# Two gated feed-forward layers around a gated-recurrence and pooling mixer

A Trainium2 kernel in raw Bass, and a series of changes to it. Each change is traced through the code, then its result is given.

The kernel runs a feed-forward layer, a mixer and a second feed-forward layer over 256 tokens, each with a pre-norm, a post-norm and a residual into `x`. Weights stream as 640 numbered halves: the sync block loads pairs into the four `raw` slots, the scalar block writes the rounded high part to `whi`, the vector block writes the remainder to `wlo`, and the tensor block forms three products of high and low parts from each weight tile into PSUM. The counters `raw_in`, `hi_ready`, `lo_ready` and `w_used` order this ring of four slots, with the scalar and vector blocks running three halves ahead of the tensor block. Between the weight halves of the mixer projection the blocks also carry out the recurrence by levels, the head norm and the pooling, ordered by counters such as `nat_ok`, `lev_ready`, `o_done` and `yrec_ok`. The pool block makes constants and inverse roots and loads the post-norm gains, the head-norm gain and the pooling weights.

## The inputs

The reference program's inputs, by name, type and shape:

~~~text
x: float32 [1, 256, 2048]
ffn1_pre_g: float32 [1, 2048]
ffn1_w_gate: float32 [1, 2048, 5632]
ffn1_w_up: float32 [1, 2048, 5632]
ffn1_w_down: float32 [1, 5632, 2048]
ffn1_post_g: float32 [1, 2048]
mix_pre_g: float32 [1, 2048]
w_in: float32 [1, 2048, 5120]
hgrn_lb_logits: float32 [2, 1024]
hgrn_g_norm: float32 [1, 128]
w_pool: float32 [1, 4, 256, 256]
pool_scale: float32 [1, 1024]
w_out: float32 [1, 2048, 2048]
mix_post_g: float32 [1, 2048]
ffn2_pre_g: float32 [1, 2048]
ffn2_w_gate: float32 [1, 2048, 5632]
ffn2_w_up: float32 [1, 2048, 5632]
ffn2_w_down: float32 [1, 5632, 2048]
ffn2_post_g: float32 [1, 2048]
~~~

## The kernel

This version passes the check below.

~~~python
import concourse.bass as bass
from concourse import mybir
from concourse.alu_op_type import AluOpType as ALU
from contextlib import ExitStack
P = 128
SEQ, D, FF = 256, 2048, 5632
TOK = SEQ // P
KC = D // P
FC = FF // P
NT = 512
FTILES = FF // NT
DN = D // NT
DH = D // 2
HEADS = DH // P
INTILES = 5 * DH // NT
WINDOWS = (2, 4, 8, 16)
WMAX = max(WINDOWS)
EPS = 1e-6
LEVELS = (1, 2, 4, 8, 16, 32, 64)
RAW = 4
RING = 4
AHEAD = RING - 1
U1 = 0
D1 = U1 + 16 * FTILES
IN = D1 + 2 * FC
OUT = IN + 8 * INTILES
U2 = OUT + 2 * KC
D2 = U2 + 16 * FTILES
END = D2 + 2 * FC
G_FFN1, G_MIX, G_FFN2, LB0, LB1, PSC = 0, 16, 32, 48, 56, 64
VROWS = 72
VEARLY = G_MIX
TB = (4, 5, 6)
JUNK = 7
def build(nc, x_d, g1pre_d, w1g_d, w1u_d, w1d_d, g1post_d, mixpre_d, win_d, lb_d, gnorm_d,
          wpool_d, psc_d, wout_d, mixpost_d, g2pre_d, w2g_d, w2u_d, w2d_d, g2post_d, out_d):
    f32 = mybir.dt.float32
    f32r = mybir.dt.float32r
    i32 = mybir.dt.int32
    ACT = mybir.ActivationFunctionType
    AX = mybir.AxisListType
    K = 1024
    base = (nc.sbuf_base + 63) // 64 * 64
    def at(name, kib, shape, dt=f32):
        return nc.alloc_sbuf_tensor_at(name, shape, dt, offset=base + int(kib * K))
    raw = at("raw", 0, [P, RAW, 2048])
    whi = at("whi", 32, [P, RING, 1024], f32r)
    wlo = at("wlo", 48, [P, RING, 1024], f32r)
    hT_hi = at("hT_hi", 64, [P, FC, SEQ], f32r)
    hT_lo = at("hT_lo", 108, [P, FC, SEQ], f32r)
    xT_hi = at("xT_hi", 152, [P, KC, SEQ], f32r)
    xT_lo = at("xT_lo", 168, [P, KC, SEQ], f32r)
    x = at("x", 184, [P, TOK, D])
    nat = at("nat", 200, [P, TOK, NT])
    ident = at("ident", 204, [P, P])
    vrow = at("vrow", 204.5, [P, P])
    vcol = at("vcol", 205, [P, VROWS])
    ss = at("ss", 205.5, [P, 6, TOK, DN])
    ms = at("ms", 205.75, [P, 6, TOK])
    rr = at("rr", 205.875, [P, 6, TOK])
    mhalf = at("mhalf", 206, [P, TOK * HEADS])
    lbt = at("lbt", 206.125, [P, 6, HEADS])
    hss = at("hss", 206.375, [P, TOK, HEADS])
    hms = at("hms", 206.5, [P, TOK, HEADS])
    hrr = at("hrr", 206.625, [P, TOK, HEADS])
    yg = at("yg", 152, [P, DN, TOK, NT])
    gpost = at("gpost", 168, [P, D])
    yT_hi = hT_hi
    yT_lo = hT_lo
    vrest = at("vrest", 64, [P, P])
    T = at("T", 64, [P, HEADS, SEQ])
    pooledT = at("pooledT", 64, [P, HEADS, SEQ])
    u_sb = at("u_sb", 72, [P, TOK, DH])
    qP = at("qP", 80, [P, HEADS, SEQ])
    osq = at("osq", 80, [P, TOK, DH])
    kR = at("kR", 88, [P, HEADS, SEQ])
    orn = at("orn", 88, [P, TOK, DH])
    v_sb = at("v_sb", 96, [P, TOK, DH])
    mask = at("mask", 104, [P, len(LEVELS), P])
    wp_sb = at("wp_sb", 108, [P, 8, 256])
    S = at("S", 124, [P, HEADS, 3 * P])
    sg = at("sg", 136, [P, TOK, DH])
    band = at("band", 144, [P, len(WINDOWS), SEQ + P])
    gn_sb = at("gn_sb", 150.5, [P, P])
    with ExitStack() as ctx:
        ps = [ctx.enter_context(nc.psum_tensor(f"ps{i}", [P, NT], f32)) for i in range(8)]
        def sem(name):
            return ctx.enter_context(nc.semaphore(name))
        raw_in = [sem(f"raw_in{i}") for i in range(RAW)]
        hi_ready, lo_ready = sem("hi_ready"), sem("lo_ready")
        w_used = sem("w_used")
        x_in = [sem(f"x_in{i}") for i in range(DN)]
        vec_in, vrest_in, gain_in, mixw_in = sem("vec_in"), sem("vrest_in"), sem("gain_in"), sem("mixw_in")
        ident_ok, consts_ok = sem("ident_ok"), sem("consts_ok")
        vcol_tr, vcol_ok = sem("vcol_tr"), sem("vcol_ok")
        silu_ok, h_ok = sem("silu_ok"), sem("h_ok")
        h_tr, h_hi, h_lo = sem("h_tr"), sem("h_hi"), sem("h_lo")
        y_done, y_free, y_sq = sem("y_done"), sem("y_free"), sem("y_sq")
        ms_ok, r_ok = sem("ms_ok"), sem("r_ok")
        xn_ok, x_sq = sem("xn_ok"), sem("x_sq")
        x_tr, x_hi, x_lo = sem("x_tr"), sem("x_hi"), sem("x_lo")
        dv, gp = sem("dv"), sem("gp")
        nat_ok, in_tr, in_ev, fk_ok = sem("nat_ok"), sem("in_tr"), sem("in_ev"), sem("fk_ok")
        lb_in, lb_exp = sem("lb_in"), sem("lb_exp")
        lev_ready, lev_done, s_last = sem("lev_ready"), sem("lev_done"), sem("s_last")
        o_done, o_sq, hms_ok, hr_ok, orn_ok = (sem(n) for n in ("o_done", "o_sq", "hms_ok", "hr_ok", "orn_ok"))
        pool_mm, pool_ev, wp_mm, yp_hi, yp_lo = (sem(n) for n in ("pool_mm", "pool_ev", "wp_mm", "yp_hi", "yp_lo"))
        yrec_ok, yr_tr, yr_hi, yr_lo = (sem(n) for n in ("yrec_ok", "yr_tr", "yr_hi", "yr_lo"))
        out_ok = sem("out_ok")
        block = ctx.enter_context(nc.Block())
        in_cols = [DH + NT * t for t in range(2)] + [NT * t for t in range(2)] + \
                  [2 * DH + NT * t for t in range(2)] + [4 * DH + NT * t for t in range(2)] + \
                  [3 * DH + NT * t for t in range(2)]
        out_kc = list(range(KC // 2, KC)) + list(range(KC // 2))
        def flat(ap):
            return ap.rearrange("p a b -> p (a b)")
        @block.sync
        def _(sp):
            def load(first_half, src, chunks, j=0):
                n = first_half // 2
                if not (isinstance(j, int) and first_half + 16 * j < 2 * RAW):
                    sp.wait_ge(lo_ready, j * 16 + (first_half - 2 * RAW + 2))
                dst = raw[:, n % RAW, :].rearrange("p (c f) -> p c f", c=chunks)
                sp.dma_start(dst, src).then_inc(raw_in[n % RAW], 16)
            def up_tile(b, j, wg, wu):
                for m, w in enumerate((wg, wu)):
                    rows = w[0].rearrange("(c p) f -> p c f", p=P)
                    for q in range(4):
                        if b == U1 and isinstance(j, int) and m == 0 and q:
                            load_x(q)
                        load(b + 8 * m + 2 * q, rows[:, 4 * q:4 * q + 4, bass.ds(j * NT, NT)], 4, j)
            def up(b, wg, wu):
                up_tile(b, 0, wg, wu)
                with sp.Fori(1, FTILES) as j:
                    up_tile(b, j, wg, wu)
            def down(b, w, order):
                rows = w[0].rearrange("(c p) n -> p c n", p=P)
                for i in range(2):
                    for n in range(0, len(order), 2):
                        load(b + len(order) * i + n, rows[:, order[n]:order[n] + 2, 1024 * i:1024 * (i + 1)], 2)
            xv = x_d[0].rearrange("(t p) d -> p t d", p=P)
            def load_x(n):
                cols = slice(n * NT, (n + 1) * NT)
                sp.dma_start(x[:, :, cols], xv[:, :, cols]).then_inc(x_in[n], 16)
            sp.dma_start(vrow[0:VEARLY, :], g1pre_d.rearrange("a (c p) -> (a c) p", p=P)).then_inc(vec_in, 16)
            load_x(0)
            up_tile(U1, 0, w1g_d, w1u_d)
            with sp.Fori(1, FTILES) as j:
                up_tile(U1, j, w1g_d, w1u_d)
            down(D1, w1d_d, list(range(FC)))
            rows = win_d[0].rearrange("(c p) f -> p c f", p=P)
            for t in range(INTILES):
                for q in range(4):
                    load(IN + 8 * t + 2 * q, rows[:, 4 * q:4 * q + 4, in_cols[t]:in_cols[t] + NT], 4)
            down(OUT, wout_d, out_kc)
            up(U2, w2g_d, w2u_d)
            down(D2, w2d_d, list(range(FC)))
            ov = out_d[0].rearrange("(t p) d -> p t d", p=P)
            for n in range(DN):
                sp.wait_ge(xn_ok, TOK * DN * 2 + TOK * (n + 1))
                sp.dma_start(ov[:, :, n * NT:(n + 1) * NT], x[:, :, n * NT:(n + 1) * NT]).then_inc(out_ok, 16)
            sp.wait_ge(out_ok, 16 * DN)
        @block.gpsimd
        def _(pool):
            count = [0]
            def link(ins):
                count[0] += 1
                ins.then_inc(gp, 1)
                pool.wait_ge(gp, count[0])
            link(nc.gpsimd.memset(ident[:], 0.0))
            nc.gpsimd.affine_select(out=ident[:], in_=ident[:], compare_op=ALU.not_equal, fill=1.0, base=0,
                                    pattern=[[-1, P]], channel_multiplier=1).then_inc(ident_ok, 1)
            link(nc.gpsimd.memset(mhalf[:], -0.5))
            def inv_root(k, half):
                pool.wait_ge(ms_ok, k + 1)
                ins = nc.gpsimd.tensor_tensor(rr[:, k, :], ms[:, k, :], mhalf[:, 0:TOK], ALU.pow)
                if half:
                    link(ins)
                    ins = nc.gpsimd.tensor_scalar(rr[:, k, :], rr[:, k, :], 0.5, None, ALU.mult)
                ins.then_inc(r_ok, 1)
            def load_gain(b, gain):
                pool.wait_ge(w_used, b)
                pool.dma_start(gpost[:], gain[0:1, :].broadcast_to([P, D])).then_inc(gain_in, 16)
            inv_root(0, False)
            load_gain(D1, g1post_d)
            inv_root(1, True)
            pool.wait_ge(w_used, IN)
            pool.dma_start(gn_sb[:], gnorm_d[0:1, :].broadcast_to([P, P])).then_inc(mixw_in, 16)
            pool.dma_start(wp_sb[:], wpool_d[0].rearrange("g (c p) d -> p (g c) d", p=P)).then_inc(mixw_in, 16)
            inv_root(2, False)
            for wi, w in enumerate(WINDOWS):
                link(nc.gpsimd.memset(band[:, wi, :], 1.0 / w))
                for t in range(w - 1):
                    link(nc.gpsimd.memset(band[:, wi, t:t + 1], 1.0 / (t + 1)))
                for c0, n in ((0, SEQ), (SEQ, P)):
                    b = band[:, wi, c0:c0 + n]
                    link(nc.gpsimd.affine_select(out=b, in_=b, compare_op=ALU.is_ge, fill=0.0, base=0,
                                                 pattern=[[1, n]], channel_multiplier=-1))
                    link(nc.gpsimd.affine_select(out=b, in_=b, compare_op=ALU.is_ge, fill=0.0, base=w - 1,
                                                 pattern=[[-1, n]], channel_multiplier=1))
                    link(nc.gpsimd.tensor_tensor(b[:, 0:P], b[:, 0:P], ident[:], ALU.subtract))
            for li, m in enumerate(LEVELS):
                link(nc.gpsimd.memset(mask[:, li, :], 1.0))
                n = P // (2 * m)
                for blk in range(2):
                    v = mask[:, li, 64 * blk:64 * blk + 64].rearrange("p (j m) -> p j m", m=m)
                    link(nc.gpsimd.affine_select(out=v, in_=v, compare_op=ALU.is_ge, fill=0.0, base=0,
                                                 pattern=[[-2 * m, n], [0, m]], channel_multiplier=1))
                    ins = nc.gpsimd.affine_select(out=v, in_=v, compare_op=ALU.is_ge, fill=0.0, base=m - 1,
                                                  pattern=[[2 * m, n], [0, m]], channel_multiplier=-1)
                    if li < len(LEVELS) - 1 or blk == 0:
                        link(ins)
            ins.then_inc(consts_ok, 1)
            pool.wait_ge(hms_ok, 1)
            nc.gpsimd.tensor_tensor(flat(hrr[:]), flat(hms[:]), mhalf[:], ALU.pow).then_inc(hr_ok, 1)
            load_gain(OUT, mixpost_d)
            inv_root(3, False)
            inv_root(4, False)
            load_gain(D2, g2post_d)
            inv_root(5, True)
        @block.scalar
        def _(act):
            def hi(g, j=0):
                if isinstance(j, int) and g + 16 * j >= END:
                    return
                act.wait_ge(raw_in[g // 2 % RAW], j * 32 + 16 * (g // 2 // RAW + 1))
                if not (isinstance(j, int) and g + 16 * j < RING):
                    act.wait_ge(w_used, j * 16 + (g - RING + 1))
                nc.scalar.activation(whi[:, g % RING, :], raw[:, g // 2 % RAW, 1024 * (g % 2):1024 * (g % 2 + 1)],
                                     ACT.Copy).then_inc(hi_ready, 1)
            squares = {x_sq: 0, y_sq: 0}
            before = []
            def square(dst, src, signal):
                if before:
                    act.wait_ge(*before[-1])
                squares[signal] += 1
                before.append((signal, squares[signal]))
                nc.scalar.activation(ps[JUNK][:], src, ACT.Square, accum_out=dst).then_inc(signal, 1)
            def x_hi_part(step, g0, s):
                act.wait_ge(x_tr, 8 * step + s + 1)
                for c in range(2):
                    k = 2 * s + c
                    ins = nc.scalar.activation(xT_hi[:, k, :], ps[TB[s % 3]][:, c * SEQ:(c + 1) * SEQ],
                                               ACT.Copy, scale=vcol[:, g0 + k:g0 + k + 1])
                ins.then_inc(x_hi, 1)
            def x_square(k, step, n):
                for t in range(TOK):
                    if step:
                        act.wait_ge(xn_ok, TOK * DN * (step - 1) + TOK * n + t + 1)
                    square(ss[:, k, t, n:n + 1], x[:, t, n * NT:(n + 1) * NT], x_sq)
            def hidden_hi(f, j):
                for c in range(2):
                    act.wait_ge(h_tr, j * 2 + (2 * FTILES * f + 1 + c))
                    nc.scalar.activation(flat(hT_hi[:, bass.ds(j * 4 + 2 * c, 2), :]), ps[4 + c][:],
                                         ACT.Copy).then_inc(h_hi, 1)
            def up_tile(b, j):
                f, k, step = (0, 0, 0) if b == U1 else (1, 4, 2)
                first = isinstance(j, int)
                for h in range(16):
                    if first and 6 <= h < 6 + DN:
                        x_square(k, step, h - 6)
                    if not first and h == 4:
                        hidden_hi(f, j - 1)
                    if h == (13 if first else 8):
                        act.wait_ge(w_used, j * 16 + (b + 8))
                        if first:
                            act.wait_ge(r_ok, k + 1)
                        for t in range(TOK):
                            nc.scalar.activation(nat[:, t, :], ps[t][:], ACT.Silu,
                                                 scale=rr[:, k, t:t + 1]).then_inc(silu_ok, 1)
                    hi(b + h + AHEAD, j)
                    if first and h < KC // 2 - 2:
                        x_hi_part(step, G_FFN2 if f else G_FFN1, h + 2)
            def up(b):
                up_tile(b, 0)
                with act.Fori(1, FTILES) as j:
                    up_tile(b, j)
                hidden_hi(0 if b == U1 else 1, FTILES - 1)
            def y_squares(k, d, b, i, n):
                if n:
                    act.wait_ge(w_used, b)
                else:
                    act.wait_ge(y_done, 2 * d + i + 1)
                for t in range(TOK):
                    square(ss[:, k, t, 2 * i + n:2 * i + n + 1], ps[2 * n + t][:], y_sq)
            def pair_end(k, d, b, i):
                y_squares(k, d, b, i, 0)
                y_squares(k, d, b, i, 1)
                hi(b + AHEAD - 1)
            def down(b, d, k):
                for i in range(2):
                    for h in range(FC - 1):
                        hi(b + FC * i + h + AHEAD)
                    pair_end(k, d, b + FC * (i + 1), i)
            for row, vec in ((G_MIX, mixpre_d), (G_FFN2, g2pre_d), (LB0, lb_d), (PSC, psc_d)):
                rows = vec.rearrange("a (c p) -> (a c) p", p=P)
                act.dma_start(vrest[row - VEARLY:row - VEARLY + rows.shape[0], :], rows).then_inc(vrest_in, 16)
            act.wait_ge(vcol_ok, 1)
            x_hi_part(0, G_FFN1, 0)
            x_hi_part(0, G_FFN1, 1)
            for g in range(AHEAD):
                hi(g)
            up(U1)
            down(D1, 0, 1)
            x_hi_part(1, G_MIX, 0)
            x_hi_part(1, G_MIX, 1)
            for p in range(8 * INTILES):
                t, h = p // 8, p % 8
                if 4 <= p < 4 + DN:
                    x_square(2, 1, p - 4)
                if p == 10:
                    act.wait_ge(lb_in, 1)
                    nc.scalar.activation(lbt[:, 0:2, :], lbt[:, 0:2, :], ACT.Exp).then_inc(lb_exp, 1)
                if 1 <= t <= 4 and h == 4:
                    act.wait_ge(in_tr, t)
                    dst, fn = (T, ACT.Sigmoid) if t <= 2 else (qP, ACT.Copy)
                    h0 = 4 * ((t - 1) % 2)
                    for c in range(2):
                        nc.scalar.activation(flat(dst[:, h0 + 2 * c:h0 + 2 * c + 2, :]), ps[4 + c][:],
                                             fn).then_inc(in_ev, 1)
                if p == 65:
                    act.wait_ge(lev_done, len(LEVELS) + 2)
                    for c in range(2):
                        nc.scalar.activation(S[:, 4 * c:4 * c + 4, 2 * P:3 * P],
                                             ps[6 + c][:].rearrange("p (h t) -> p h t", h=4),
                                             ACT.Copy).then_inc(s_last, 1)
                if p == 68:
                    act.wait_ge(o_done, 1)
                    for c in range(4):
                        nc.scalar.activation(osq[:, c // 2, NT * (c % 2):NT * (c % 2 + 1)], ps[4 + c][:],
                                             ACT.Square).then_inc(o_sq, 1)
                if p == 73:
                    act.wait_ge(pool_mm, 1)
                    for c in range(2):
                        nc.scalar.activation(flat(pooledT[:, 2 * c:2 * c + 2, :]), ps[4 + c][:],
                                             ACT.Copy).then_inc(pool_ev, 1)
                if p == 76:
                    act.wait_ge(wp_mm, 1)
                    for c in range(8):
                        ins = nc.scalar.activation(yT_hi[:, 8 + c, :], ps[4 + c // 2][:, SEQ * (c % 2):SEQ * (c % 2 + 1)],
                                                   ACT.Copy, scale=vcol[:, PSC + c:PSC + c + 1])
                        if c % 2:
                            ins.then_inc(yp_hi, 1)
                hi(IN + p + AHEAD)
                if p < KC // 2 - 2:
                    x_hi_part(1, G_MIX, p + 2)
                if h == 7:
                    act.wait_ge(w_used, IN + 8 * t + 8)
                    if t == 0:
                        act.wait_ge(r_ok, 3)
                    if 1 <= t <= 3:
                        act.wait_ge(in_tr, t)
                    dst = nat if t < 4 else (v_sb, u_sb, sg)[(t - 4) // 2]
                    c0 = 0 if t < 4 else NT * (t % 2)
                    for b in range(TOK):
                        nc.scalar.activation(dst[:, b, c0:c0 + NT], ps[2 * (t % 2) + b][:],
                                             ACT.Silu if t >= 8 else ACT.Copy,
                                             scale=rr[:, 2, b:b + 1]).then_inc(nat_ok, 1)
            for i in range(2):
                for h in range(KC):
                    if i == 0 and h in (0, 4):
                        act.wait_ge(yr_tr, h // 4 + 1)
                        for c in range(2):
                            nc.scalar.activation(flat(yT_hi[:, h + 2 * c:h + 2 * c + 2, :]), ps[4 + h // 2 + c][:],
                                                 ACT.Copy).then_inc(yr_hi, 1)
                    if h < KC - 1:
                        hi(OUT + KC * i + h + AHEAD)
                pair_end(3, 1, OUT + KC * (i + 1), i)
            x_hi_part(2, G_FFN2, 0)
            x_hi_part(2, G_FFN2, 1)
            up(U2)
            down(D2, 2, 5)
        @block.vector
        def _(dve):
            count = [0]
            V = nc.vector
            def link(ins):
                count[0] += 1
                ins.then_inc(dv, 1)
                dve.wait_ge(dv, count[0])
            def lo(g, j=0):
                if isinstance(j, int) and g + 16 * j >= END:
                    return
                dve.wait_ge(hi_ready, j * 16 + (g + 1))
                V.tensor_tensor(wlo[:, g % RING, :], raw[:, g // 2 % RAW, 1024 * (g % 2):1024 * (g % 2 + 1)],
                                whi[:, g % RING, :].bitcast(f32), ALU.subtract).then_inc(lo_ready, 1)
            def x_lo_part(step, g0, s):
                dve.wait_ge(x_hi, 8 * step + s + 1)
                for c in range(2):
                    k = 2 * s + c
                    ins = V.scalar_tensor_tensor(out=xT_lo[:, k, :], in0=ps[TB[s % 3]][:, c * SEQ:(c + 1) * SEQ],
                                                 scalar=vcol[:, g0 + k:g0 + k + 1], in1=xT_hi[:, k, :].bitcast(f32),
                                                 op0=ALU.mult, op1=ALU.subtract)
                ins.then_inc(x_lo, 1)
            def mean_square(k, signal, n):
                dve.wait_ge(signal, n)
                link(V.tensor_reduce(out=ms[:, k, :], in_=ss[:, k, :, :], op=ALU.add, axis=AX.X))
                V.tensor_scalar(ms[:, k, :], ms[:, k, :], 1.0 / D, EPS, ALU.mult, ALU.add).then_inc(ms_ok, 1)
            def hidden_lo(f, j):
                for c in range(2):
                    dve.wait_ge(h_hi, j * 2 + (2 * FTILES * f + 1 + c))
                    V.tensor_tensor(flat(hT_lo[:, bass.ds(j * 4 + 2 * c, 2), :]), ps[4 + c][:],
                                    flat(hT_hi[:, bass.ds(j * 4 + 2 * c, 2), :]).bitcast(f32),
                                    ALU.subtract).then_inc(h_lo, 1)
            def up_tile(b, j):
                f, k, step = (0, 0, 0) if b == U1 else (1, 4, 2)
                first = isinstance(j, int)
                for h in range(16):
                    if first and h == 11:
                        mean_square(k, x_sq, TOK * DN * (step + 1))
                    if not first and h == 4:
                        hidden_lo(f, j - 1)
                    lo(b + h + AHEAD, j)
                    if first:
                        x_after_half(step, 3, G_FFN2 if f else G_FFN1, h)
                dve.wait_ge(w_used, j * 16 + (b + 16))
                for t in range(TOK):
                    dve.wait_ge(silu_ok, j * 2 + (2 * FTILES * f + t + 1))
                    V.scalar_tensor_tensor(out=nat[:, t, :], in0=ps[2 + t][:], scalar=rr[:, k, t:t + 1],
                                           in1=nat[:, t, :], op0=ALU.mult, op1=ALU.mult).then_inc(h_ok, 1)
            def up(b):
                up_tile(b, 0)
                with dve.Fori(1, FTILES) as j:
                    up_tile(b, j)
                hidden_lo(0 if b == U1 else 1, FTILES - 1)
            def y_gain(d, i, tiles):
                for n, t in tiles:
                    dve.wait_ge(y_sq, 8 * d + 4 * i + 2 * n + t + 1)
                    c = 2 * i + n
                    V.tensor_tensor(yg[:, c, t, :], ps[2 * n + t][:], gpost[:, c * NT:(c + 1) * NT],
                                    ALU.mult).then_inc(y_free, 1)
            def pair_end(d, k, b, i, g0):
                y_gain(d, i, ((0, 0), (0, 1), (1, 0)))
                if i:
                    mean_square(k, y_sq, 8 * (d + 1))
                y_gain(d, i, ((1, 1),))
                if i:
                    residual(d, k, g0)
                lo(b + AHEAD - 1)
            def residual(d, k, g0):
                dve.wait_ge(r_ok, k + 1)
                dve.wait_ge(y_free, 12 * (d + 1))
                for n in range(2 if g0 is not None else DN):
                    residual_tile(k, n)
                if g0 is not None:
                    x_lo_part(d + 1, g0, 0)
                    x_lo_part(d + 1, g0, 1)
            def residual_tile(k, n):
                for t in range(TOK):
                    xt = x[:, t, n * NT:(n + 1) * NT]
                    V.scalar_tensor_tensor(out=xt, in0=yg[:, n, t, :], scalar=rr[:, k, t:t + 1], in1=xt,
                                           op0=ALU.mult, op1=ALU.add).then_inc(xn_ok, 1)
            def x_after_half(step, k, g0, h):
                if h < KC // 2 - 2:
                    x_lo_part(step, g0, h + 2)
                if step and h in (0, 2):
                    residual_tile(k, 2 + h // 2)
            def down(b, d, k, g0):
                dve.wait_ge(gain_in, 16 * (d + 1))
                for i in range(2):
                    for h in range(FC - 1):
                        lo(b + FC * i + h + AHEAD)
                    pair_end(d, k, b + FC * (i + 1), i, g0)
            dve.wait_ge(vcol_tr, 1)
            V.tensor_copy(vcol[:, 0:VEARLY], ps[0][:, 0:VEARLY]).then_inc(vcol_ok, 1)
            dve.wait_ge(vcol_ok, 1)
            x_lo_part(0, G_FFN1, 0)
            x_lo_part(0, G_FFN1, 1)
            for g in range(AHEAD):
                lo(g)
            dve.wait_ge(vcol_tr, 2)
            V.tensor_copy(vcol[:, VEARLY:VROWS], ps[3][:, 0:VROWS - VEARLY]).then_inc(vcol_ok, 1)
            up(U1)
            down(D1, 0, 1, G_MIX)
            def level_pairs(tensor, m):
                return flat(tensor[:]).rearrange("p (g two m) -> p g two m", two=2, m=m)
            def take_level(li):
                m = LEVELS[li]
                dve.wait_ge(lev_done, li + 2)
                for c in range(2):
                    for q in range(4):
                        h = 4 * c + q
                        dst = S[:, h, 0:SEQ].rearrange("p (g two m) -> p g two m", two=2, m=m)[:, :, 1, :]
                        msk = mask[:, li, :].rearrange("p (g m) -> p g m", m=m).bitcast(i32)
                        V.copy_predicated(dst, msk, ps[6 + c][:, P * q:P * (q + 1)].rearrange("p (g m) -> p g m", m=m))
            def next_level(li):
                m = LEVELS[li]
                q, k, f = level_pairs(qP, m), level_pairs(kR, m), level_pairs(T, m)
                n = 1024 // m
                whole = [f[:, :, side, m - 1:m].broadcast_to([P, n, m]) for side in range(2)]
                V.tensor_tensor(q[:, :, 1, :], q[:, :, 1, :], whole[0], ALU.mult)
                ins = V.tensor_tensor(k[:, :, 0, :], k[:, :, 0, :], whole[1], ALU.mult)
                if li < len(LEVELS) - 1:
                    link(ins)
                    ins = V.tensor_tensor(f[:, :, 1, m - 1:m], f[:, :, 1, m - 1:m], f[:, :, 0, m - 1:m], ALU.mult)
                link(ins)
            for p in range(8 * INTILES):
                t, h = p // 8, p % 8
                if p == 7:
                    l0, l1, tmp, lb, omlb, rec = (lbt[:, n, :] for n in range(6))
                    link(V.tensor_tensor(tmp, vcol[:, LB0:LB0 + 8], vcol[:, LB1:LB1 + 8], ALU.max))
                    V.tensor_tensor(l0, vcol[:, LB0:LB0 + 8], tmp, ALU.subtract)
                    V.tensor_tensor(l1, vcol[:, LB1:LB1 + 8], tmp, ALU.subtract).then_inc(lb_in, 1)
                if p == 8:
                    mean_square(2, x_sq, TOK * DN * 2)
                if p == 11:
                    dve.wait_ge(lb_exp, 1)
                    link(V.tensor_tensor(tmp, l0, l1, ALU.add))
                    link(V.reciprocal(rec, tmp))
                    link(V.tensor_tensor(lb, l0, rec, ALU.mult))
                    link(V.tensor_scalar(omlb, lb, -1.0, 1.0, ALU.mult, ALU.add))
                if t in (1, 2) and h == 5:
                    dve.wait_ge(in_ev, 2 * t)
                    h0 = 4 * (t - 1)
                    for hh in range(h0, h0 + 4):
                        ins = V.tensor_scalar(T[:, hh, :], T[:, hh, :], omlb[:, hh:hh + 1], lb[:, hh:hh + 1],
                                              ALU.mult, ALU.add)
                    link(ins)
                    V.tensor_scalar(flat(kR[:, h0:h0 + 4, :]), flat(T[:, h0:h0 + 4, :]), -1.0, 1.0,
                                    ALU.mult, ALU.add).then_inc(fk_ok, 1)
                if p == 40:
                    dve.wait_ge(lev_done, 1)
                    for c in range(4):
                        for q in range(2):
                            V.tensor_tensor(S[:, 2 * c + q, 0:SEQ].rearrange("p (b t) -> p b t", b=2),
                                            ps[4 + c][:, SEQ * q:SEQ * (q + 1)].rearrange("p (b t) -> p b t", b=2),
                                            ident[:].unsqueeze(1).broadcast_to([P, 2, P]), ALU.mult)
                    link(V.tensor_tensor(flat(qP[:]), flat(qP[:]), flat(T[:]), ALU.mult))
                    V.sem_inc(lev_ready, 1)
                    dve.wait_ge(consts_ok, 1)
                if p > 40 and (p - 40) % 3 == 0 and (p - 40) // 3 <= len(LEVELS):
                    li = (p - 40) // 3 - 1
                    take_level(li)
                    next_level(li)
                    V.sem_inc(lev_ready, 1)
                if p == 69:
                    dve.wait_ge(o_sq, 4)
                    link(V.tensor_reduce(out=hss[:], in_=osq[:].rearrange("p t (h v) -> p t h v", v=P),
                                         op=ALU.add, axis=AX.X))
                    V.tensor_scalar(hms[:], hss[:], 1.0 / P, EPS, ALU.mult, ALU.add).then_inc(hms_ok, 1)
                if p == 70:
                    dve.wait_ge(hr_ok, 1)
                    for c in range(4):
                        b, h0 = c // 2, 4 * (c % 2)
                        V.tensor_tensor(orn[:, b, P * h0:P * (h0 + 4)].rearrange("p (h v) -> p h v", v=P),
                                        ps[4 + c][:].rearrange("p (h v) -> p h v", v=P),
                                        hrr[:, b, h0:h0 + 4].unsqueeze(2).broadcast_to([P, 4, P]),
                                        ALU.mult).then_inc(orn_ok, 1)
                if p == 71:
                    dve.wait_ge(mixw_in, 32)
                    dve.wait_ge(orn_ok, 4)
                    o3 = orn[:].rearrange("p t (h v) -> p (t h) v", v=P)
                    link(V.tensor_tensor(o3, o3, gn_sb[:].unsqueeze(1).broadcast_to([P, 2 * HEADS, P]), ALU.mult))
                if p == 73:
                    dve.wait_ge(pool_mm, 1)
                    for c in range(2, 4):
                        V.tensor_copy(flat(pooledT[:, 2 * c:2 * c + 2, :]), ps[4 + c][:]).then_inc(pool_ev, 1)
                if p == 75:
                    dve.wait_ge(nat_ok, 18)
                    for b in range(TOK):
                        V.tensor_tensor(orn[:, b, 0:NT], orn[:, b, 0:NT], sg[:, b, 0:NT], ALU.mult).then_inc(yrec_ok, 1)
                if p == 77:
                    for c in range(4):
                        dve.wait_ge(yp_hi, c + 1)
                        for q in range(2):
                            n = 2 * c + q
                            ins = V.scalar_tensor_tensor(out=yT_lo[:, 8 + n, :], in0=ps[4 + c][:, SEQ * q:SEQ * (q + 1)],
                                                         scalar=vcol[:, PSC + n:PSC + n + 1],
                                                         in1=yT_hi[:, 8 + n, :].bitcast(f32),
                                                         op0=ALU.mult, op1=ALU.subtract)
                        ins.then_inc(yp_lo, 1)
                lo(IN + p + AHEAD)
                x_after_half(1, 1, G_MIX, p)
            dve.wait_ge(nat_ok, 20)
            for b in range(TOK):
                V.tensor_tensor(orn[:, b, NT:DH], orn[:, b, NT:DH], sg[:, b, NT:DH], ALU.mult).then_inc(yrec_ok, 1)
            for i in range(2):
                for h in range(KC):
                    if i == 0 and h in (0, 4):
                        for c in range(2):
                            dve.wait_ge(yr_hi, h // 2 + c + 1)
                            V.tensor_tensor(flat(yT_lo[:, h + 2 * c:h + 2 * c + 2, :]), ps[4 + h // 2 + c][:],
                                            flat(yT_hi[:, h + 2 * c:h + 2 * c + 2, :]).bitcast(f32),
                                            ALU.subtract).then_inc(yr_lo, 1)
                    if h < KC - 1:
                        lo(OUT + KC * i + h + AHEAD)
                if i == 0:
                    dve.wait_ge(gain_in, 32)
                pair_end(1, 3, OUT + KC * (i + 1), i, G_FFN2)
            up(U2)
            down(D2, 2, 5, None)
        @block.tensor
        def _(pe):
            mm = nc.tensor.matmul
            def three(bank, a_hi, a_lo, s, c0, start, stop):
                mm(bank, a_hi, whi[:, s, c0:c0 + NT], start=start, stop=False)
                mm(bank, a_hi, wlo[:, s, c0:c0 + NT], start=False, stop=False)
                return mm(bank, a_lo, whi[:, s, c0:c0 + NT], start=False, stop=stop)
            def narrow_half(g, j, n, banks, wait=None):
                pe.wait_ge(lo_ready, j * 16 + (g + 1))
                for c in range(2):
                    k = 2 * n + c
                    for t in range(TOK):
                        ins = three(banks[t][:], xT_hi[:, k, t * P:(t + 1) * P], xT_lo[:, k, t * P:(t + 1) * P],
                                    g % RING, c * NT, k == 0, k == KC - 1)
                ins.then_inc(w_used, 1)
            def wide_tile(g, n, first, last, k, a_hi, a_lo, i=0, free=None):
                for t in range(TOK):
                    if free is not None:
                        pe.wait_ge(y_free, i * 4 + (free + 2 * n + t + 1))
                    ins = three(ps[2 * n + t][:], a_hi[:, k, t * P:(t + 1) * P], a_lo[:, k, t * P:(t + 1) * P],
                                g % RING, n * NT, first, last)
                return ins
            def wide_pair(b, order, a_hi, a_lo, free, before, i=0, per=0):
                last = len(order) - 1
                for h, k in enumerate(order[:-2]):
                    before(h)
                    pe.wait_ge(lo_ready, i * per + (b + h + 1))
                    for n in range(2):
                        ins = wide_tile(b + h, n, h == 0, False, k, a_hi, a_lo, i, free if h == 0 else None)
                    ins.then_inc(w_used, 1)
                pe.wait_ge(lo_ready, i * per + (b + last + 1))
                for n in range(2):
                    for h in (last - 1, last):
                        ins = wide_tile(b + h, n, False, h == last, order[h], a_hi, a_lo)
                        if n and h < last:
                            ins.then_inc(w_used, 1)
                    if n == 0:
                        ins.then_inc(y_done, 1)
                ins.then_inc(w_used, 1)
            def transpose_x(step, s):
                if step:
                    pe.wait_ge(xn_ok, 8 * (step - 1) + 2 * (s // 2) + 2)
                elif s % 2 == 0:
                    pe.wait_ge(x_in[s // 2], 16)
                if 8 * step + s >= 3:
                    pe.wait_ge(x_lo, 8 * step + s - 2)
                for c in range(2):
                    k = 2 * s + c
                    for t in range(TOK):
                        ins = nc.tensor.transpose(ps[TB[s % 3]][:, c * SEQ + t * P:c * SEQ + (t + 1) * P],
                                                  x[:, t, k * P:(k + 1) * P], ident[:])
                ins.then_inc(x_tr, 1)
            def x_before_half(step, h):
                if h == 0:
                    transpose_x(step, 0)
                if h + 1 < KC // 2:
                    transpose_x(step, h + 1)
                pe.wait_ge(x_lo, 8 * step + h + 1)
            def transpose_tile(src, c0, banks, signal, each):
                for c in range(2):
                    for q in range(2):
                        for t in range(TOK):
                            n = c0 + P * (2 * c + q)
                            ins = nc.tensor.transpose(ps[banks[c]][:, q * SEQ + t * P:q * SEQ + (t + 1) * P],
                                                      src[:, t, n:n + P], ident[:])
                    if each or c:
                        ins.then_inc(signal, 1)
            def hidden(f, j):
                pe.wait_ge(h_ok, j * 2 + (2 * FTILES * f + 2))
                if not isinstance(j, int) or j:
                    pe.wait_ge(h_lo, j * 2 + 2 * FTILES * f)
                transpose_tile(nat, 0, (4, 5), h_tr, True)
            def up_tile(b, j):
                f, step = (0, 0) if b == U1 else (1, 2)
                first = isinstance(j, int)
                for h in range(16):
                    if not first and h == 3:
                        hidden(f, j - 1)
                    if first and h < 8:
                        x_before_half(step, h)
                    if first and not f and h == 1:
                        n = VROWS - VEARLY
                        pe.wait_ge(vrest_in, 64)
                        nc.tensor.transpose(ps[3][:, 0:n], vrest[0:n, :], ident[0:n, 0:n]).then_inc(vcol_tr, 1)
                    if first and not f and h == 8:
                        pe.wait_ge(vcol_ok, 2)
                    if h == 0 and (f or not first):
                        pe.wait_ge(silu_ok, j * 2 + 2 * FTILES * f)
                    if h == 8 and (f or not first):
                        pe.wait_ge(h_ok, j * 2 + 2 * FTILES * f)
                    narrow_half(b + h, j, h % 8, ps[0:2] if h < 8 else ps[2:4])
            def up(b):
                up_tile(b, 0)
                with pe.Fori(1, FTILES) as j:
                    up_tile(b, j)
                hidden(0 if b == U1 else 1, FTILES - 1)
            def down(b, d):
                pe.sem_inc(y_free, 4)
                f = 0 if b == D1 else 1
                pe.wait_ge(h_lo, 2 * FTILES * (f + 1) - 2)
                def before(h):
                    if h == FC - 4:
                        pe.wait_ge(h_lo, 2 * FTILES * (f + 1))
                with pe.Fori(0, 2) as i:
                    wide_pair(b, list(range(FC)), hT_hi, hT_lo, 12 * d, before, i, FC)
            pe.wait_ge(ident_ok, 1)
            pe.wait_ge(vec_in, 16)
            nc.tensor.transpose(ps[0][:, 0:VEARLY], vrow[0:VEARLY, :], ident[0:VEARLY, 0:VEARLY]).then_inc(vcol_tr, 1)
            up(U1)
            down(D1, 0)
            for p in range(8 * INTILES):
                t, h = p // 8, p % 8
                if t == 0:
                    x_before_half(1, h)
                if h == 0 and t >= 2:
                    pe.wait_ge(nat_ok, 2 * (t - 1))
                narrow_half(IN + p, 0, h, ps[2 * (t % 2):2 * (t % 2) + 2])
                if 1 <= t <= 4 and h == 2:
                    pe.wait_ge(nat_ok, 2 * t)
                    if t > 1:
                        pe.wait_ge(in_ev, 2 * (t - 1))
                    transpose_tile(nat, 0, (4, 5), in_tr, False)
                if p == 37:
                    pe.wait_ge(in_ev, 8)
                    pe.wait_ge(fk_ok, 2)
                    for hh in range(HEADS):
                        for b in range(TOK):
                            n = 2 * hh + b
                            ins = mm(ps[4 + n // 4][:, P * (n % 4):P * (n % 4 + 1)], kR[:, hh, P * b:P * (b + 1)],
                                     qP[:, hh, P * b:P * (b + 1)], start=True, stop=True)
                    ins.then_inc(lev_done, 1)
                if p >= 41 and (p - 41) % 3 == 0 and (p - 41) // 3 < len(LEVELS):
                    li = (p - 41) // 3
                    m = LEVELS[li]
                    pe.wait_ge(lev_ready, li + 1)
                    for hh in range(HEADS):
                        for b in range(TOK):
                            n = 2 * hh + b
                            right = qP[:, hh, P * b:P * (b + 1)].rearrange("p (g two m) -> p g two m", two=2, m=m)
                            ins = mm(ps[6 + n // 8][:, 64 * (n % 8):64 * (n % 8 + 1)].rearrange("p (g m) -> p g m", m=m),
                                     kR[:, hh, P * b:P * (b + 1)], right[:, :, 1, :], start=True, stop=True)
                    ins.then_inc(lev_done, 1)
                if p == 62:
                    pe.wait_ge(lev_ready, len(LEVELS) + 1)
                    for hh in range(HEADS):
                        ins = mm(ps[6 + hh // 4][:, P * (hh % 4):P * (hh % 4 + 1)], kR[:, hh, 0:P],
                                 qP[:, hh, P:2 * P], start=True, stop=True)
                    ins.then_inc(lev_done, 1)
                if p == 66:
                    pe.wait_ge(s_last, 2)
                    pe.wait_ge(nat_ok, 12)
                    for hh in range(HEADS):
                        cols = slice(P * (hh % 4), P * (hh % 4 + 1))
                        vc = slice(P * hh, P * (hh + 1))
                        mm(ps[4 + hh // 4][:, cols], S[:, hh, 0:P], v_sb[:, 0, vc], start=True, stop=True)
                        mm(ps[6 + hh // 4][:, cols], S[:, hh, 2 * P:3 * P], v_sb[:, 0, vc], start=True, stop=False)
                        ins = mm(ps[6 + hh // 4][:, cols], S[:, hh, P:2 * P], v_sb[:, 1, vc], start=False, stop=True)
                    ins.then_inc(o_done, 1)
                if p == 71:
                    pe.wait_ge(orn_ok, 4)
                    pe.wait_ge(nat_ok, 16)
                    pe.wait_ge(consts_ok, 1)
                    for n in range(8):
                        dst = ps[4 + n // 2][:, SEQ * (n % 2):SEQ * (n % 2 + 1)]
                        mm(dst, u_sb[:, 0, P * n:P * (n + 1)], band[:, n // 2, 0:SEQ], start=True, stop=False)
                        ins = mm(dst[:, P:SEQ], u_sb[:, 1, P * n:P * (n + 1)], band[:, n // 2, SEQ:SEQ + P],
                                 start=False, stop=True)
                    ins.then_inc(pool_mm, 1)
                if p == 74:
                    pe.wait_ge(pool_ev, 4)
                    pe.wait_ge(mixw_in, 32)
                    for g in range(4):
                        for db in range(2):
                            for cb in range(2):
                                ins = mm(ps[4 + g][:, SEQ * db:SEQ * (db + 1)], wp_sb[:, 2 * g + cb, P * db:P * (db + 1)],
                                         pooledT[:, 2 * g + cb, :], start=cb == 0, stop=cb == 1)
                    ins.then_inc(wp_mm, 1)
                if p == 78:
                    pe.wait_ge(yrec_ok, 2)
                    pe.wait_ge(yp_lo, 4)
                    transpose_tile(orn, 0, (4, 5), yr_tr, False)
            pe.wait_ge(nat_ok, 20)
            pe.sem_inc(y_free, 4)
            def before_first(h):
                if h == 3:
                    pe.wait_ge(yrec_ok, 4)
                    transpose_tile(orn, NT, (6, 7), yr_tr, False)
                if h in (8, 12):
                    pe.wait_ge(yr_lo, 2 * (h // 4 - 1))
            wide_pair(OUT, out_kc, yT_hi, yT_lo, 12, before_first)
            wide_pair(OUT + KC, out_kc, yT_hi, yT_lo, 16, lambda h: None)
            up(U2)
            down(D2, 2)
_INS = ["x", "ffn1_pre_g", "ffn1_w_gate", "ffn1_w_up", "ffn1_w_down", "ffn1_post_g", "mix_pre_g", "w_in",
        "hgrn_lb_logits", "hgrn_g_norm", "w_pool", "pool_scale", "w_out", "mix_post_g", "ffn2_pre_g",
        "ffn2_w_gate", "ffn2_w_up", "ffn2_w_down", "ffn2_post_g"]
_OUTS = [((1, SEQ, D), "float32")]
def kernel(**inputs):
    import numpy as _np
    import concourse.bacc as _bacc
    from concourse import mybir as _mybir
    from concourse.bass_utils import run_bass_kernel_spmd as _run
    nc = _bacc.Bacc("TRN2", target_bir_lowering=False, num_devices=1)
    arrays, args = {}, []
    for name in _INS:
        a = _np.ascontiguousarray(inputs[name])
        arrays[f"in_{name}_dram"] = a
        args.append(nc.dram_tensor(f"in_{name}_dram", a.shape, _mybir.dt.from_np(a.dtype), kind="ExternalInput").ap())
    for i, (shape, dtype) in enumerate(_OUTS):
        dt = _mybir.dt.from_np(_np.dtype(dtype))
        args.append(nc.dram_tensor(f"out_{i}_dram", shape, dt, kind="ExternalOutput").ap())
    build(nc, *args)
    r = _run(nc, [arrays], core_ids=[0])
    return r.results[0]["out_0_dram"]
~~~

## The check

Each version is built for the chip and then run in the instruction-level simulator with its race detector on. The run must end, and the outputs must be finite and agree with the reference within bounds. A version can fail by a data race (a PSUM bank conflict among them), a semaphore race, a deadlock, NaN or inf, wrong values, a read of memory that it has not written, or a refusal by the build. The simulator fills memory that was never written with NaN and refuses most reads of bytes that still belong to an earlier tile.

## Change 1, to the kernel above

~~~diff
--- before.py
+++ after.py
@@ -739,7 +739,7 @@
                     ins.then_inc(lev_done, 1)
                 if p == 66:
                     pe.wait_ge(s_last, 2)
-                    pe.wait_ge(nat_ok, 12)
+                    pe.wait_ge(nat_ok, 4)
                     for hh in range(HEADS):
                         cols = slice(P * (hh % 4), P * (hh % 4 + 1))
                         vc = slice(P * hh, P * (hh + 1))
~~~

The change lowers the tensor block's wait on `nat_ok` at `p == 66`, ahead of the matmuls that read `S` and `v_sb`, from 12 to 4. Two things are to be checked: whether both column halves of `v_sb` are completely written before those matmuls read them, and whether the waits that the tensor block passes up to `p == 66`, on `s_last` and earlier on `nat_ok`, order those writes.

Each projection tile ends on the scalar block at `h == 7` with two activations that increment `nat_ok`, one per token block. By `(v_sb, u_sb, sg)[(t - 4) // 2]`, tiles 4 and 5 write `v_sb`, with `c0` 0 and 512; they are increments 9 to 12. The readers at `p == 66` are in tile 8. Two halves earlier, at `p` = 64, the tensor block passed `if h == 0 and t >= 2: pe.wait_ge(nat_ok, 2 * (t - 1))`, which is 14 there. ScalarE's queue is strict FIFO and only these activations raise `nat_ok`, so at 14 all four writes of `v_sb` are complete. The wait for 4 finds its count already passed, as a wait for 12 would.

`s_last` reaches 2 through the two copies at `p == 65` on the scalar block, queued behind the `v_sb` writes of `p` = 39 and 47. Those copies fill `S[:, :, 256:384]` and free banks 6 and 7. The other columns of `S` are covered by the wait for `lev_ready` 8 at `p == 62`. Every operand remains ordered.

Verdict: it passes the check.

Result: the version passed the check.

## Change 2, to the kernel above

~~~diff
--- before.py
+++ after.py
@@ -30,6 +30,7 @@
 G_FFN1, G_MIX, G_FFN2, LB0, LB1, PSC = 0, 16, 32, 48, 56, 64
 VROWS = 72
 VEARLY = G_MIX
+BY_DMA = (5, 13)
 TB = (4, 5, 6)
 JUNK = 7
 def build(nc, x_d, g1pre_d, w1g_d, w1u_d, w1d_d, g1post_d, mixpre_d, win_d, lb_d, gnorm_d,
@@ -46,6 +47,7 @@
     raw = at("raw", 0, [P, RAW, 2048])
     whi = at("whi", 32, [P, RING, 1024], f32r)
     wlo = at("wlo", 48, [P, RING, 1024], f32r)
+    wacc = at("wacc", 48, [P, RING, 1024])
     hT_hi = at("hT_hi", 64, [P, FC, SEQ], f32r)
     hT_lo = at("hT_lo", 108, [P, FC, SEQ], f32r)
     xT_hi = at("xT_hi", 152, [P, KC, SEQ], f32r)
@@ -89,6 +91,7 @@
         raw_in = [sem(f"raw_in{i}") for i in range(RAW)]
         hi_ready, lo_ready = sem("hi_ready"), sem("lo_ready")
         w_used = sem("w_used")
+        neg_ok, acc_in = sem("neg_ok"), sem("acc_in")
         x_in = [sem(f"x_in{i}") for i in range(DN)]
         vec_in, vrest_in, gain_in, mixw_in = sem("vec_in"), sem("vrest_in"), sem("gain_in"), sem("mixw_in")
         ident_ok, consts_ok = sem("ident_ok"), sem("consts_ok")
@@ -181,7 +184,18 @@
             def load_gain(b, gain):
                 pool.wait_ge(w_used, b)
                 pool.dma_start(gpost[:], gain[0:1, :].broadcast_to([P, D])).then_inc(gain_in, 16)
+            def residual_halves(b, wg, wu):
+                f = 0 if b == U1 else 1
+                for j in range(1, FTILES):
+                    for m, (h, w) in enumerate(zip(BY_DMA, (wg, wu))):
+                        c = 2 * (h % 8)
+                        rows = w[0].rearrange("(c p) f -> p c f", p=P)
+                        dst = wacc[:, (b + h) % RING, :].rearrange("p (c f) -> p c f", c=2)
+                        pool.wait_ge(neg_ok, j * 2 + (2 * (FTILES - 1) * f + m - 1))
+                        pool.dma_start(dst, rows[:, c:c + 2, bass.ds(j * NT, NT)],
+                                       accum_op=ALU.add).then_inc(acc_in, 16)
             inv_root(0, False)
+            residual_halves(U1, w1g_d, w1u_d)
             load_gain(D1, g1post_d)
             inv_root(1, True)
             pool.wait_ge(w_used, IN)
@@ -216,6 +230,7 @@
             load_gain(OUT, mixpost_d)
             inv_root(3, False)
             inv_root(4, False)
+            residual_halves(U2, w2g_d, w2u_d)
             load_gain(D2, g2post_d)
             inv_root(5, True)
         @block.scalar
@@ -228,6 +243,10 @@
                     act.wait_ge(w_used, j * 16 + (g - RING + 1))
                 nc.scalar.activation(whi[:, g % RING, :], raw[:, g // 2 % RAW, 1024 * (g % 2):1024 * (g % 2 + 1)],
                                      ACT.Copy).then_inc(hi_ready, 1)
+            def hi_and_minus(g, j):
+                hi(g, j)
+                nc.scalar.activation(wlo[:, g % RING, :], raw[:, g // 2 % RAW, 1024 * (g % 2):1024 * (g % 2 + 1)],
+                                     ACT.Copy, scale=-1.0).then_inc(neg_ok, 1)
             squares = {x_sq: 0, y_sq: 0}
             before = []
             def square(dst, src, signal):
@@ -268,7 +287,10 @@
                         for t in range(TOK):
                             nc.scalar.activation(nat[:, t, :], ps[t][:], ACT.Silu,
                                                  scale=rr[:, k, t:t + 1]).then_inc(silu_ok, 1)
-                    hi(b + h + AHEAD, j)
+                    if not first and h + AHEAD in BY_DMA:
+                        hi_and_minus(b + h + AHEAD, j)
+                    else:
+                        hi(b + h + AHEAD, j)
                     if first and h < KC // 2 - 2:
                         x_hi_part(step, G_FFN2 if f else G_FFN1, h + 2)
             def up(b):
@@ -410,7 +432,12 @@
                         mean_square(k, x_sq, TOK * DN * (step + 1))
                     if not first and h == 4:
                         hidden_lo(f, j - 1)
-                    lo(b + h + AHEAD, j)
+                    if not first and h + AHEAD in BY_DMA:
+                        m = BY_DMA.index(h + AHEAD)
+                        dve.wait_ge(neg_ok, j * 2 + (2 * (FTILES - 1) * f + m - 1))
+                        dve.sem_inc(lo_ready, 1)
+                    else:
+                        lo(b + h + AHEAD, j)
                     if first:
                         x_after_half(step, 3, G_FFN2 if f else G_FFN1, h)
                 dve.wait_ge(w_used, j * 16 + (b + 16))
@@ -679,6 +706,8 @@
                         pe.wait_ge(silu_ok, j * 2 + 2 * FTILES * f)
                     if h == 8 and (f or not first):
                         pe.wait_ge(h_ok, j * 2 + 2 * FTILES * f)
+                    if not first and h in BY_DMA:
+                        pe.wait_ge(acc_in, j * 32 + (32 * (FTILES - 1) * f + 16 * BY_DMA.index(h) - 16))
                     narrow_half(b + h, j, h % 8, ps[0:2] if h < 8 else ps[2:4])
             def up(b):
                 up_tile(b, 0)
~~~

The change has two halves per later up tile get their low part from a negated copy in `wlo` plus an accumulating DMA through `wacc`, an alias of it, while the vector block only increments `lo_ready`. Two things are to be checked: whether `lo_ready` reaches each count only after every earlier `lo` has finished, and whether `acc_in` holds `narrow_half` until the sum has landed.

`lo` attaches its increment of `lo_ready` to the subtract, so that increment fires on completion. In later tiles `dve.sem_inc(lo_ready, 1)` stands alone. In tile `j` = 1 of `U1` it first serves half 21, after a wait for `neg_ok` 1. That copy follows `hi` of half 21, which waited for `w_used` 18: the tensor block had finished half 17 and so had seen `lo_ready` 18. Nothing here covers the subtracts of halves 18, 19 and 20.

The Trainium skill's page "PSUM — Partial Sum Buffer" says that a sequencer instruction waits only for earlier ones to be dispatched. The bare increment can therefore raise `lo_ready` from 18 to 19 while the subtract of half 18 is running. `narrow_half` for half 18 waits for 19, passes, and reads `wlo` slot 2 unfinished.

`acc_in` guards half 21 at 16, one DMA's worth. The next DMA needs the copy of half 29, hence `w_used` 26, after that wait, so two are never in flight. This place holds, but half 18 has no such wait, and its count is ambiguous.

Verdict: it fails with a semaphore race.

Result: the version failed with a semaphore race.

~~~text
SemaphoreRace: DVE (I-2429) increments semaphore 105:lo_ready from 21 to 22 and is not ordered after PE (I-3896)'s wait for it >= 19, which can be met by DVE (I-2403) (incremented it to 19) and also by this update: on hardware the wait may pass after either.
~~~

## Change 3, to the kernel above

~~~diff
--- before.py
+++ after.py
@@ -30,6 +30,7 @@
 G_FFN1, G_MIX, G_FFN2, LB0, LB1, PSC = 0, 16, 32, 48, 56, 64
 VROWS = 72
 VEARLY = G_MIX
+BY_DMA = (5, 13)
 TB = (4, 5, 6)
 JUNK = 7
 def build(nc, x_d, g1pre_d, w1g_d, w1u_d, w1d_d, g1post_d, mixpre_d, win_d, lb_d, gnorm_d,
@@ -89,6 +90,7 @@
         raw_in = [sem(f"raw_in{i}") for i in range(RAW)]
         hi_ready, lo_ready = sem("hi_ready"), sem("lo_ready")
         w_used = sem("w_used")
+        neg_ok, acc_in = sem("neg_ok"), sem("acc_in")
         x_in = [sem(f"x_in{i}") for i in range(DN)]
         vec_in, vrest_in, gain_in, mixw_in = sem("vec_in"), sem("vrest_in"), sem("gain_in"), sem("mixw_in")
         ident_ok, consts_ok = sem("ident_ok"), sem("consts_ok")
@@ -181,7 +183,18 @@
             def load_gain(b, gain):
                 pool.wait_ge(w_used, b)
                 pool.dma_start(gpost[:], gain[0:1, :].broadcast_to([P, D])).then_inc(gain_in, 16)
+            def residual_halves(b, wg, wu):
+                f = 0 if b == U1 else 1
+                for j in range(1, FTILES):
+                    for m, (h, w) in enumerate(zip(BY_DMA, (wg, wu))):
+                        c = 2 * (h % 8)
+                        rows = w[0].rearrange("(c p) f -> p c f", p=P)
+                        dst = wlo[:, (b + h) % RING, :].rearrange("p (c f) -> p c f", c=2)
+                        pool.wait_ge(neg_ok, j * 2 + (2 * (FTILES - 1) * f + m - 1))
+                        pool.dma_start(dst, rows[:, c:c + 2, bass.ds(j * NT, NT)],
+                                       accum_op=ALU.add).then_inc(acc_in, 16)
             inv_root(0, False)
+            residual_halves(U1, w1g_d, w1u_d)
             load_gain(D1, g1post_d)
             inv_root(1, True)
             pool.wait_ge(w_used, IN)
@@ -216,6 +229,7 @@
             load_gain(OUT, mixpost_d)
             inv_root(3, False)
             inv_root(4, False)
+            residual_halves(U2, w2g_d, w2u_d)
             load_gain(D2, g2post_d)
             inv_root(5, True)
         @block.scalar
@@ -228,6 +242,10 @@
                     act.wait_ge(w_used, j * 16 + (g - RING + 1))
                 nc.scalar.activation(whi[:, g % RING, :], raw[:, g // 2 % RAW, 1024 * (g % 2):1024 * (g % 2 + 1)],
                                      ACT.Copy).then_inc(hi_ready, 1)
+            def hi_and_minus(g, j):
+                hi(g, j)
+                nc.scalar.activation(wlo[:, g % RING, :], raw[:, g // 2 % RAW, 1024 * (g % 2):1024 * (g % 2 + 1)],
+                                     ACT.Copy, scale=-1.0).then_inc(neg_ok, 1)
             squares = {x_sq: 0, y_sq: 0}
             before = []
             def square(dst, src, signal):
@@ -268,7 +286,10 @@
                         for t in range(TOK):
                             nc.scalar.activation(nat[:, t, :], ps[t][:], ACT.Silu,
                                                  scale=rr[:, k, t:t + 1]).then_inc(silu_ok, 1)
-                    hi(b + h + AHEAD, j)
+                    if not first and h + AHEAD in BY_DMA:
+                        hi_and_minus(b + h + AHEAD, j)
+                    else:
+                        hi(b + h + AHEAD, j)
                     if first and h < KC // 2 - 2:
                         x_hi_part(step, G_FFN2 if f else G_FFN1, h + 2)
             def up(b):
@@ -410,7 +431,13 @@
                         mean_square(k, x_sq, TOK * DN * (step + 1))
                     if not first and h == 4:
                         hidden_lo(f, j - 1)
-                    lo(b + h + AHEAD, j)
+                    if not first and h + AHEAD in BY_DMA:
+                        m = BY_DMA.index(h + AHEAD)
+                        dve.wait_ge(neg_ok, j * 2 + (2 * (FTILES - 1) * f + m - 1))
+                        dve.wait_ge(lo_ready, j * 16 + (b + h + AHEAD))
+                        dve.sem_inc(lo_ready, 1)
+                    else:
+                        lo(b + h + AHEAD, j)
                     if first:
                         x_after_half(step, 3, G_FFN2 if f else G_FFN1, h)
                 dve.wait_ge(w_used, j * 16 + (b + 16))
@@ -679,6 +706,8 @@
                         pe.wait_ge(silu_ok, j * 2 + 2 * FTILES * f)
                     if h == 8 and (f or not first):
                         pe.wait_ge(h_ok, j * 2 + 2 * FTILES * f)
+                    if not first and h in BY_DMA:
+                        pe.wait_ge(acc_in, j * 32 + (32 * (FTILES - 1) * f + 16 * BY_DMA.index(h) - 16))
                     narrow_half(b + h, j, h % 8, ps[0:2] if h < 8 else ps[2:4])
             def up(b):
                 up_tile(b, 0)
~~~

The change builds the low part of two halves per later up tile from a negated copy and an accumulating DMA into `wlo`, with the vector block incrementing `lo_ready` after waits on `neg_ok` and `lo_ready`. Two things are to be checked: whether each `acc_in` threshold is reached only when that half's DMA has landed, and whether `dve.sem_inc(lo_ready, 1)` follows all earlier `lo` writes.

Each accumulating DMA adds 16 to `acc_in`, two per tile over ten tiles, 320 per layer. The thresholds are 32j - 16 for half 5 and 32j for half 13, plus 320 in `U2`. The Trainium skill's page "DMA: Bandwidth & Descriptors" warns that two DMAs in flight on one semaphore can fill each other's counts. Here the DMA of half 29 waits for `neg_ok` 2, whose copy follows `hi` with `w_used` 26; the tensor block completes half 25 only after waiting for `acc_in` 16 at half 21. Half 37 likewise needs `w_used` 34, beyond half 29's wait. At most one of these DMAs is in flight at a time, so each threshold means landed data.

For half 21 the vector block waits for `neg_ok` 1 and then for `lo_ready` 16 + 5 = 21. The 21 earlier increments sit on finished `lo` subtracts or on an increment ordered this way, so `dve.sem_inc(lo_ready, 1)` can supply only the 22nd. `neg_ok` also shows that the scalar block has finished reading `raw`, so `load` may refill the slot.

Verdict: it passes the check.

Result: the version passed the check.

## Change 4, to the kernel above

~~~diff
--- before.py
+++ after.py
@@ -556,7 +556,7 @@
                     for c in range(2, 4):
                         V.tensor_copy(flat(pooledT[:, 2 * c:2 * c + 2, :]), ps[4 + c][:]).then_inc(pool_ev, 1)
                 if p == 75:
-                    dve.wait_ge(nat_ok, 18)
+                    dve.wait_ge(nat_ok, 10)
                     for b in range(TOK):
                         V.tensor_tensor(orn[:, b, 0:NT], orn[:, b, 0:NT], sg[:, b, 0:NT], ALU.mult).then_inc(yrec_ok, 1)
                 if p == 77:
~~~

The change lowers the vector block's wait on `nat_ok` at `p == 75`, ahead of the multiply of `orn` by `sg` over columns `0:NT`, from 18 to 10. Two things are to be checked: whether both token blocks of `sg[:, b, 0:NT]` are written before the multiply reads them, and whether the waits passed earlier in the vector block, including `hi_ready` in `lo`, order those writes.

In tile 8 the scalar block writes `sg[:, b, 0:NT]` for both token blocks, since `c0` is `NT * (t % 2)` = 0. These activations are issued at `p` = 71, after `hi(IN + p + AHEAD)`, and carry increments 17 and 18 of `nat_ok`. A wait for 10 reaches only tile 4, so this line alone does not cover them.

The vector block has passed other waits by then. At `p` = 72 its `lo` handles half `IN` + 75 and waits for `hi_ready` `IN` + 76. The scalar block issues that `hi` at its own `p` = 72, behind both `sg` writes. The Trainium skill's page "PSUM — Partial Sum Buffer" states that ScalarE's queue is strict FIFO and that an increment attached to an engine instruction fires on completion. So `hi_ready` `IN` + 76 means that both `sg` writes are complete, and the waits at `p` = 73 and 74 lie later still.

`orn` is settled by the `link` at `p == 71`. The other columns of `sg` are still read only after `dve.wait_ge(nat_ok, 20)`.

Verdict: it passes the check.

Result: the version passed the check.

## Change 5, on top of change 3

~~~diff
--- before.py
+++ after.py
@@ -185,7 +185,7 @@
                 pool.dma_start(gpost[:], gain[0:1, :].broadcast_to([P, D])).then_inc(gain_in, 16)
             def residual_halves(b, wg, wu):
                 f = 0 if b == U1 else 1
-                for j in range(1, FTILES):
+                with pool.Fori(1, FTILES) as j:
                     for m, (h, w) in enumerate(zip(BY_DMA, (wg, wu))):
                         c = 2 * (h % 8)
                         rows = w[0].rearrange("(c p) f -> p c f", p=P)
~~~

The change turns the Python loop over `j` in `residual_halves` into a `pool.Fori` loop, so that the wait and the DMA's source columns depend on a runtime index. Two things are to be checked: whether the `neg_ok` threshold evaluates to the same count in every iteration, and whether the accumulating DMA with `bass.ds(j * NT, NT)` adds the matching weight columns into the right `wlo` slot.

The loop runs `j` from 1 to 10, and `f`, `m`, `h` and `c` remain Python values, so only `j` is read at run time. The wait `j * 2 + (2 * (FTILES - 1) * f + m - 1)` gives 1 and 2 on the first trip and 19 and 20 on the last; `U2` adds 20. The scalar block's loop increments `neg_ok` once for each such half, in that order, so every count names its own negated copy. Each trip issues two DMAs, 32 on `acc_in`, matching the tensor block's 32j - 16 and 32j.

The source takes chunks 10 and 11, since `c` is `2 * (h % 8)` = 10 for both 5 and 13, and columns `bass.ds(j * NT, NT)`, the expression that the sync block's loop already uses for `raw`. Half 5 comes from `wg` and half 13 from `wu`; both are the second 1024 elements of their `raw` slot, where those chunks lie. The destination is `(b + h) % RING` = 1 for `b` 0 and 376. Sixteen halves per tile turn the ring of four exactly four times, so slot 1 is right on every trip.

Verdict: it passes the check.

Result: the version passed the check.
